# A change to a kernel

A Trainium2 kernel in raw Bass. Each change is traced through the code before it is run; then its result is given, and at the end why.

## The inputs

From the reference program:

~~~python
D_MODEL = 1024
BATCH = 1
SEQ = 512
DEPTH = 1
D_A = 512
HEAD_DIM_A = 128
N_HEADS_A = D_A // HEAD_DIM_A
CHUNK_A = 64
N_HEADS_B = 8
HEAD_DIM_B = 64
D_B = N_HEADS_B * HEAD_DIM_B
IDX_HEADS = 8
IDX_DIM = 64
TOPK_MAX = 256
Q_BLOCK = 128
N_BUCKETS = 32
MAX_DISTANCE = 128
ALPHA = (2 * DEPTH) ** 0.25
BETA = (8 * DEPTH) ** -0.25
LN_EPS = 1e-5
RMS_EPS = 1e-6
SPLITS = [D_A, D_A, D_A, D_A, D_B, D_B, D_B, D_B, IDX_HEADS * IDX_DIM, IDX_DIM, IDX_HEADS, D_MODEL, D_MODEL]
N_IN = sum(SPLITS)
kernel_name = "hgrn2_dsa_gated_hybrid_deepnorm"
_drawn_inputs = setup_inputs
def setup_inputs(seed: int = 0) -> dict:
    key = jax.random.key(seed)
    ks = jax.random.split(key, 12)
    f32 = jnp.float32
    x = jax.random.normal(ks[0], (BATCH, SEQ, D_MODEL), f32)
    w_in = jax.random.normal(ks[1], (DEPTH, D_MODEL, N_IN), f32) * D_MODEL ** -0.5
    b_in = jax.random.normal(ks[2], (DEPTH, N_IN), f32) * 0.02
    w_up_a = jax.random.normal(ks[3], (DEPTH, D_A, D_MODEL), f32) * (D_A ** -0.5) * BETA
    w_up_b = jax.random.normal(ks[4], (DEPTH, D_B, D_MODEL), f32) * (D_B ** -0.5) * BETA
    w_out = jax.random.normal(ks[5], (DEPTH, D_MODEL, D_MODEL), f32) * (D_MODEL ** -0.5) * BETA
    lb_logits = jax.random.normal(ks[6], (DEPTH, D_A), f32) * 0.5
    norm_a_g = 1.0 + 0.02 * jax.random.normal(ks[7], (DEPTH, D_A), f32)
    rel_bias = jax.random.normal(ks[8], (N_BUCKETS, N_HEADS_B), f32) * 0.5
    ln_g = 1.0 + 0.02 * jax.random.normal(ks[9], (DEPTH, D_MODEL), f32)
    ln_b = 0.02 * jax.random.normal(ks[10], (DEPTH, D_MODEL), f32)
    return {"x": x, "w_in": w_in, "b_in": b_in, "w_up_a": w_up_a, "w_up_b": w_up_b, "w_out": w_out,
            "lb_logits": lb_logits, "norm_a_g": norm_a_g, "rel_bias": rel_bias, "ln_g": ln_g, "ln_b": ln_b}
def setup_inputs(seed=0):
    import zlib
    import numpy as np
    out = dict(_drawn_inputs(seed))
    spreads = {}
    factors = {'b_in': 8.0,
     'w_up_b': 2.876,
     'norm_a_g': 8.0,
     'rel_bias': 8.0,
     'ln_g': 2.845,
     'ln_b': 2.92}
    for name, (base, spread) in spreads.items():
        noise = np.random.default_rng([zlib.crc32(name.encode()), seed]).standard_normal(out[name].shape)
        drawn = base * np.exp(spread * noise) if base else spread * noise
        out[name] = __import__('jax').numpy.asarray(drawn.astype(out[name].dtype))
    for name, factor in factors.items():
        out[name] = (out[name] * factor).astype(out[name].dtype)
    return out
~~~

## The kernel

This version passes the check below. Parts that the changes do not touch are left out, as marked.

~~~python
from contextlib import ExitStack
import numpy as np
import concourse.bass as bass
from concourse import mybir
F32 = mybir.dt.float32
F32R = mybir.dt.float32r
I32 = mybir.dt.int32
ALU = mybir.AluOpType
ACT = mybir.ActivationFunctionType
P = 128
D_MODEL, SEQ, DEPTH = 1024, 512, 1
D_A = D_B = 512
HEADS_A, HEADS_B, HEADS_I = 4, 8, 8
TOPK = min(256, SEQ // 4)
BUCKETS, MAX_DISTANCE = 32, 128
ALPHA = (2 * DEPTH) ** 0.25
LN_EPS, RMS_EPS = 1e-5, 1e-6
KT = D_MODEL // P
TB = SEQ // P
UW = 256
QSCALE = 64 ** -0.5
WSCALE = HEADS_I ** -0.5
NEG = -1e30
TAKEN = -3e38
F_FLOOR = -40.0
SEG = 64
NSEG = SEQ // SEG
LEVELS = (64, 32, 16, 8, 4, 2, 1)
UNITS = ["kiwi", "qi0", "qi1", "zb0", "zb1", "za0", "za1", "qb0", "kb0", "vb0", "qb1", "kb1", "vb1",
         "ia0", "ia1", "fa0", "fa1", "qa0", "qa1", "ga0", "ga1", "ga2", "ga3",
         "gb0", "gb1", "up0", "gb2", "up1", "gb3", "up2", "up3"]
NMAIN = len(UNITS)
NOUT = 4
NU = NMAIN + NOUT
COLUMNS = {"qa": 0, "fa": 512, "ia": 1024, "za": 1536, "qb": 2048, "kb": 2560, "vb": 3072, "zb": 3584,
           "qi": 4096, "ki": 4608, "wi": 4672, "ga": 4680, "gb": 5704}
WKI = 64 + HEADS_I
NPROJ = [sum(n != "kiwi" and not n.startswith("up") for n in UNITS[:u]) for u in range(NMAIN + 1)]
DOTS = [(b, h) for b in range(1, TB) for h in range(HEADS_I)]
ITEMS = [(b, 4 * g + h) for g in range(2) for b in range(TB) for h in range(4)]
GROUPS = [(g, b) for g in range(2) for b in range(TB)]
QK0 = len(DOTS)
TREE0 = QK0 + len(ITEMS)
N_CONSTS = 6
T5W = 3 * P
TREE = [("diag", 0), ("diag", 1), ("lv", 0), ("lv", 1), ("128", 0), ("lv", 2),
        ("256", 0), ("lv", 3), ("256", 1), ("lv", 4), ("lv", 5), ("lv", 6)]
NTREE = len(TREE)
Q_DOTS = 4 * 3
Q_ITEM = [39 + 2 * (i // 2) if i < 16 else 55 + 4 * ((i - 16) // 2) // 3 for i in range(len(ITEMS))]
Q_GROUP = [Q_ITEM[4 * n + 3] + 4 for n in range(len(GROUPS))]
Q_PREP = (64, 68)
Q_NEAR = (70, 77)
Q_TREE = (73, 82)
TREE_AT = (0, 0, 1, 1, 2, 2, 3, 3, 4, 4, 5, 6)
Q_MERGE = Q_TREE[1] + 10
LO_DVE = (0, 1) + tuple(range(Q_PREP[0] // 4 + 1, Q_MERGE // 4 + 2))
ROUNDS = TOPK // 8
DMA_SCRATCH, CONST_BYTES, ALIGNED = 4096, 128, 6144
FAR_COPIES = [sum(b >= 2 and h % 4 < 2 for b, h in ITEMS[:i + 1]) for i in range(len(ITEMS))]
def topk_rounds():
    plan = {}
    for b, first, per in ((1, 18, 1.8), (2, 27, 1.8), (3, 36, 1.8)):
        for r in range(ROUNDS):
            plan.setdefault(first + int(r / per), []).append((b, r))
    return plan
def hybrid_kernel(nc, x_t, x_tok, w_units, w_kiwi, b_cols, b_ia, b_vb, lb_cols, g_cols, rel_bias,
                  ln_g, ln_b, one_hot, ident, causal, tree_masks, out):
    with ExitStack() as ctx:
        def sb(name, shape, dt=F32, stack=ctx):
            return stack.enter_context(nc.sbuf_tensor(name, shape, dt))
        def sem(name):
            return ctx.enter_context(nc.semaphore(name))
        sb("align", [P, (ALIGNED - DMA_SCRATCH - CONST_BYTES) // 4])
        x_hi, x_lo = (sb(n, [P, KT, SEQ], F32R) for n in ("x_hi", "x_lo"))
        w_raw = sb("w_raw", [P, 2, KT * UW])
        w_hi, w_lo = (sb(n, [P, 2, KT, UW], F32R) for n in ("w_hi", "w_lo"))
        z_a = sb("z_a", [P, HEADS_A, SEQ])
        z_b = sb("z_b", [P, HEADS_B // 2, SEQ])
        U1 = 78 * 1024 + 512
        with ExitStack() as s:
            k_hi2, k_lo2 = sb("k_hi2", [P, SEQ], F32R, s), sb("k_lo2", [P, SEQ], F32R, s)
            with ExitStack() as s2:
                q_hl = sb("q_hl", [P, HEADS_I, SEQ], F32R, s2)
            q_b, k_b = sb("q_b", [P, 4, SEQ], stack=s), sb("k_b", [P, 4, SEQ], stack=s)
            score = {b: sb(f"score{b}", [P, (b + 1) * P], stack=s) for b in range(1, TB)}
            wi_t = score[TB - 1][64:WKI, :]
            relus = sb("relus", [P, 2, SEQ], stack=s)
            v_b = sb("v_b", [P, TB, D_B], stack=s)
            with ExitStack() as s2:
                kiwi_raw = sb("kiwi_raw", [P, KT, WKI], stack=s2)
                kiwi_hi, kiwi_lo = (sb(n, [P, KT, WKI], F32R, s2) for n in ("kiwi_hi", "kiwi_lo"))
            t5 = sb("t5", [P, HEADS_B, 2 * P], stack=s)
            t5_turned = sb("t5_turned", [P, HEADS_B, 2 * P], stack=s)
            pen = {b: sb(f"pen{b}", [P, (b + 1) * P], stack=s) for b in range(1, TB)}
            logit = sb("logit", [P, 2, SEQ], stack=s)
            prob = sb("prob", [P, 4, SEQ], stack=s)
            prob_t = sb("prob_t", [P, 4, SEQ], stack=s)
        with ExitStack() as s:
            cum = sb("cum", [P, HEADS_A, SEQ], stack=s)
            q_a = sb("q_a", [P, HEADS_A, SEQ], stack=s)
            k_a = sb("k_a", [P, HEADS_A, SEQ], stack=s)
            reset = sb("reset", [P, SEQ], stack=s)
            far_f = sb("far_f", [P, 4, 2, 4], stack=s)
            far_g = sb("far_g", [P, 2, NSEG], stack=s)
            sb("to_v_b", [P, 640 - 48], stack=s)
            q_c = sb("q_c", [P, 2, 2, SEQ // 2], stack=s)
            square = sb("square", [P, 2, SEQ], stack=s)
            q_r, k_l = sb("q_r", [P, 2, SEQ], stack=s), sb("k_l", [P, 2, SEQ], stack=s)
            dec = sb("dec", [P, 2, 2 * SEQ], stack=s)
            with ExitStack() as s2:
                dec_1, log_1 = (sb(n, [P, 2, 2 * SEQ], stack=s2) for n in ("dec_1", "log_1"))
            att = sb("att", [P, 2, TB, SEQ], stack=s)
            far = sb("far", [P, 4, 2, SEQ // 2], stack=s)
        with ExitStack() as s:
            o_hi, o_lo = (sb(n, [P, 8, SEQ], F32R, s) for n in ("o_hi", "o_lo"))
            m_hi, m_lo = (sb(n, [P, KT, SEQ], F32R, s) for n in ("m_hi", "m_lo"))
            g_b = sb("g_b", [P, 4, SEQ], stack=s)
            mix = sb("mix", [P, 2, SEQ], stack=s)
        with ExitStack() as s:
            y_sb = sb("y_sb", [P, TB, D_MODEL], stack=s)
        sb("over", [P, U1 // 4])
        with ExitStack() as s:
            v_a = sb("v_a", [P, TB, D_A], stack=s)
            gate_a = sb("gate_a", [P, KT, SEQ], stack=s)
        with ExitStack() as s:
            hot_sb, table = sb("hot_sb", [BUCKETS, T5W], stack=s), sb("table", [HEADS_B, T5W], stack=s)
            rel_sb = sb("rel_sb", [BUCKETS, HEADS_B], stack=s)
            sb("under", [P, 2048 - 2 * T5W - HEADS_B], stack=s)
            x_raw = sb("x_raw", [P, KT, SEQ], stack=s)
        with ExitStack() as s:
            ln_gb = sb("ln_gb", [P, 2, D_MODEL], stack=s)
            x_res = sb("x_res", [P, TB, D_MODEL], stack=s)
        sb("over_2", [P, 6 * 1024])
        k_c = sb("k_c", [P, 2, 2 * SEQ])
        id_sb = sb("id_sb", [P, P])
        causal_sb = sb("causal_sb", [P, P])
        ones_sb = sb("ones_sb", [P, P])
        masks_sb = sb("masks_sb", [P, len(LEVELS) - 2, 64], I32)
        bias = sb("bias", [P, 2 * NMAIN])
        bias_q = sb("bias_q", [P, 2 * NMAIN])
        bias_ia, bias_vb = sb("bias_ia", [P, D_A]), sb("bias_vb", [P, D_B])
        w_idx = sb("w_idx", [P, TB, HEADS_I])
        lb = sb("lb", [P, 7, HEADS_A])
        g_a = sb("g_a", [P, HEADS_A])
        eps = sb("eps", [P, 2])
        best8 = sb("best8", [P, 8])
        nmax = sb("nmax", [P, 4])
        prob_sum, prob_rcp = sb("prob_sum", [P, 4]), sb("prob_rcp", [P, 4])
        stats, aggr, rstd = sb("stats", [P, TB, 2, 6]), sb("aggr", [P, TB, 2]), sb("rstd", [P, TB, 2])
        ps = [ctx.enter_context(nc.psum_tensor(f"bank{i}", [P, 512], F32)) for i in range(8)]
        proj_bank, log_bank, turn_bank, out_bank = ps[0:2], ps[2:4], ps[4:6], ps[6:8]
        kiwi_bank = out_bank[0]
        up_bank = log_bank + turn_bank
        y_bank = [out_bank + proj_bank, log_bank + turn_bank]
        t5_row = nc.dram_tensor("t5_row", [HEADS_B, T5W], F32).ap()
        x_in = [sem(f"x_in{k}") for k in range(KT)]
        w_in = [[sem(f"w_in{j}_{a}") for a in range(2)] for j in range(2)]
        early_in = sem("early_in")
        k_hi_done, q_hi_done, wi_done, kiwi_out, k_twice = (
            sem(n) for n in ("k_hi_done", "q_hi_done", "wi_done", "kiwi_out", "k_twice"))
        kiwi_in, wi_turned = sem("kiwi_in"), sem("wi_turned")
        consts_in, table_in, row_out, t5_in = sem("consts_in"), sem("table_in"), sem("row_out"), sem("t5_in")
        t5_done, logit_far = sem("t5_done"), sem("logit_far")
        ln_in = sem("ln_in")
        res_in = [sem(f"res_in{t}") for t in range(TB)]
        y_out = sem("y_out")
        table_full, table_done = sem("table_full"), sem("table_done")
        pool_set, bias_q_done = sem("pool_set"), sem("bias_q_done")
        lb_step, lb_exp, lb_log, dve_step = (sem(n) for n in ("lb_step", "lb_exp", "lb_log", "dve_step"))
        x_hi_done, x_lo_done = sem("x_hi_done"), sem("x_lo_done")
        hi_done, lo_done, lo_dve = sem("hi_done"), sem("lo_done"), sem("lo_dve")
        part_done = sem("part_done")
        proj_out = [sem(f"proj_out{j}") for j in range(2)]
        log_full, log_out = sem("log_full"), [sem(f"log_out{j}") for j in range(2)]
        turn_full, turn_out = sem("turn_full"), [sem(f"turn_out{j}") for j in range(2)]
        pv_done, recur_done = sem("pv_done"), sem("recur_done")
        out_out = [sem(f"out_out{j}") for j in range(2)]
        up_out = [sem(f"up_out{j}") for j in range(4)]
        w_idx_done, relu_used, pen_done = sem("w_idx_done"), sem("relu_used"), sem("pen_done")
        logit_pre, exp_done, rcp_done, norm_done = (sem(n) for n in ("logit_pre", "exp_done", "rcp_done", "norm_done"))
        z_sig, gate_a_done = sem("z_sig"), sem("gate_a_done")
        f_dve, f_act, cum_done, k_done = (sem(n) for n in ("forget_dve", "forget_act", "cum_done", "k_done"))
        seg_decay, rl_done, near_done = sem("seg_decay"), sem("rl_done"), sem("near_done")
        reset_set, far_done = sem("reset_set"), sem("far_done")
        dist_end, dist_pool, dist_dve = sem("dist_end"), sem("dist_pool"), sem("dist_dve")
        fac_done, qk_done = sem("fac_done"), sem("qk_done")
        sq_done, rms_done, branch_a = (sem(n) for n in ("sq_done", "rms_done", "branch_a"))
        o_hi_done, o_lo_done = sem("o_hi_done"), sem("o_lo_done")
        mix_done, m_hi_done, m_lo_done = (sem(n) for n in ("mix_done", "m_hi_done", "m_lo_done"))
        y_full, y_aggr = sem("y_full"), sem("y_aggr")
        ln_log, ln_rstd, y_done = sem("ln_log"), sem("ln_rstd"), sem("y_done")
        rounds = topk_rounds()
        def unit_width(u):
            return WKI if u < NMAIN and UNITS[u] == "kiwi" else UW
        def raw(u):
            return kiwi_raw if u == 0 else w_raw[:, u % 2, :].rearrange("p (k n) -> p k n", k=KT)
        def split_target(u, kiwi, over_x, ring):
            if u == 0:
                return kiwi
            if NMAIN <= u < NMAIN + 2:
                c = (u - NMAIN) * UW
                return over_x[:, :, c:c + UW]
            return ring[:, u % 2, :, :]
        def wait_split_target(eng, u):
            gb3, up2, up3 = (UNITS.index(n) for n in ("gb3", "up2", "up3"))
            last = {NMAIN: gb3, NMAIN + 1: gb3, NMAIN + 2: up2, NMAIN + 3: up3}.get(u, u - 2)
            if last >= 1:
                eng.wait_ge(part_done, parts(last, 1))
        def parts(u, i):
            return 2 * u + i if u else 1
        def wait_lo(eng, u, n):
            if u in LO_DVE:
                eng.wait_ge(lo_dve, 4 * LO_DVE.index(u) + n)
            else:
                eng.wait_ge(lo_done, 4 * (u - sum(d < u for d in LO_DVE)) + n)
        def wait_proj_out(eng, name, i):
            eng.wait_ge(proj_out[i], NPROJ[UNITS.index(name)] + 1)
        def wait_log_out(eng, idx):
            eng.wait_ge(log_out[idx % 2], idx // 2 + 1)
        def wait_turn_out(eng, idx):
            eng.wait_ge(turn_out[idx % 2], idx // 2 + 1)
        def wait_tree_out(eng, p):
            wait_log_out(eng, TREE0 + NTREE * (p + 1) - 2)
            wait_log_out(eng, TREE0 + NTREE * (p + 1) - 1)
        def wait_lvl_multiplied(eng, p, lv):
            eng.wait_ge(log_full, TREE0 + NTREE * p + TREE.index(("lv", lv)) + 1)
        def items_at(q):
            return [i for i in range(len(ITEMS)) if Q_ITEM[i] == q]
        def groups_at(q):
            return [n for n in range(len(GROUPS)) if Q_GROUP[n] == q]
        def rows(h):
            return slice(64 * (h % 2), 64 * (h % 2) + 64)
        def queries(b):
            return slice(b * P, b * P + P)
        def tree_at(q):
            return [(p, n) for p in range(2) for n in range(NTREE) if Q_TREE[p] + TREE_AT[n] == q]
        def flat(ap):
            return ap.rearrange("p a t -> p (a t)")
        def groups(tile, h):
            return tile.rearrange("p (n w) -> p n w", w=2 * h)
        def strided(base, dims):
            return bass.AP(base.tensor, base.offset, [list(base.ap[0])] + dims)
        def forget_tiles(p):
            return (dec_1, log_1) if p else (dec, k_c)
        def att_blocks(a, h=None):
            step = SEQ + P
            if h is None:
                return strided(att[:, a, 0, 0:P], [[step, TB], [1, P]])
            return strided(att[:, a, 0, h:P], [[step, TB], [2 * h, 64 // h], [1, h]])
        def z_part(n):
            return (z_b if n < 4 else z_a)[:, n % 4, :]
        def wait_dist(eng, p, lv):
            if lv % 2:
                eng.wait_ge(dist_dve, 3 * p + lv // 2 + 1)
            else:
                eng.wait_ge(dist_pool, 3 * p + lv // 2)
        def part_out_at(q):
            u, i = (q // 4 - 1, 1) if q % 4 == 0 else (q // 4, 0)
            if u < 0 or q % 2 or not UNITS[u][2:].isdigit():
                return None
            return UNITS[u][:2], 2 * int(UNITS[u][2]) + i
        def merged_at(q):
            part = part_out_at(q)
            return part[1] if part and part[0] == "up" else None
        def level_distance(engine, p, lv):
            h = LEVELS[lv]
            c = groups(flat(cum[:, 2 * p:2 * p + 2, :]), h)
            return engine.tensor_tensor(groups(dec[:, lv % 2, :], h), c,
                                        c[:, :, h - 1:h].broadcast_to([P, 2 * SEQ // (2 * h), 2 * h]), ALU.subtract)
        block = ctx.enter_context(nc.Block())
        @block.sync
        def _(sp):
            def load_half(u, a):
                c = slice(a * KT // 2 * UW, (a + 1) * KT // 2 * UW)
                sp.dma_start(w_raw[:, u % 2, c], w_units[u - 1][:, c]).then_inc(w_in[u % 2][a], 16)
            for k in range(KT):
                sp.dma_start(x_raw[:, k, :], x_t[:, k, :]).then_inc(x_in[k], 16)
                if k == 1:
                    load_half(1, 0)
                if k == 4:
                    load_half(1, 1)
            for u in range(2, NU):
                if u >= 3:
                    wait_lo(sp, u - 2, 4)
                for a in range(2):
                    load_half(u, a)
                if u == 3:
                    sp.wait_ge(table_done, 1)
                    sp.dma_start(t5_row, table[:]).then_inc(row_out, 16)
                if u == 5:
                    sp.wait_ge(row_out, 16)
                    slid = bass.AP(t5_row.tensor, t5_row.offset, [[1, P], [T5W, HEADS_B], [1, 2 * P]])
                    sp.dma_start(t5_turned[:], slid).then_inc(t5_in, 16)
            sp.wait_ge(recur_done, HEADS_A)
            sp.dma_start(ln_gb[:, 0, :], ln_g.partition_broadcast(P)).then_inc(ln_in, 16)
            sp.dma_start(ln_gb[:, 1, :], ln_b.partition_broadcast(P)).then_inc(ln_in, 16)
            sp.wait_ge(mix_done, KT)
            for t in range(TB):
                sp.dma_start(x_res[:, t, :], x_tok[t]).then_inc(res_in[t], 16)
            for t in range(TB):
                for half in range(2):
                    c = slice(half * 512, half * 512 + 512)
                    sp.wait_ge(y_done, 2 * t + half + 1)
                    sp.dma_start(out[t][:, c], y_sb[:, t, c]).then_inc(y_out, 16)
            sp.wait_ge(y_out, 16 * 2 * TB)
        @block.tensor
        def _(pe):
            def split_product(dst, a_hi, a_lo, b_hi, b_lo, first, last):
                nc.tensor.matmul(dst, a_hi, b_hi, start=first, stop=False)
                nc.tensor.matmul(dst, a_hi, b_lo, start=False, stop=False)
                return nc.tensor.matmul(dst, a_lo, b_hi, start=False, stop=last)
            def wait_piece(u, k):
                if k % 2 == 0:
                    wait_lo(pe, u, k // 2 + 1)
                if u == 0:
                    pe.wait_ge(x_lo_done, k + 1)
            def wait_bank(u, i):
                if NPROJ[u]:
                    pe.wait_ge(proj_out[i], NPROJ[u])
            def quarter_f(u, i, j):
                if j == 0:
                    wait_bank(u, i)
                c = slice(i * P, i * P + P)
                for k in range(4 * j, 4 * j + 4):
                    if i == 0:
                        wait_piece(u, k)
                    mm = split_product(proj_bank[i][:], w_hi[:, u % 2, k, c], w_lo[:, u % 2, k, c],
                                       x_hi[:, k, :], x_lo[:, k, :], k == 0, k == KT - 1)
                if j == 1:
                    mm.then_inc(part_done, 1)
            def opening():
                def kiwi(k):
                    wait_piece(0, k)
                    return split_product(kiwi_bank[0:WKI, :], kiwi_hi[:, k, :], kiwi_lo[:, k, :],
                                         x_hi[:, k, :], x_lo[:, k, :], k == 0, k == KT - 1)
                def first_qi(i, k):
                    wait_piece(1, k)
                    c = slice(i * P, i * P + P)
                    return split_product(proj_bank[i][:], w_hi[:, 1, k, c], w_lo[:, 1, k, c],
                                         x_hi[:, k, :], x_lo[:, k, :], k == 0, k == KT - 1)
                for k in range(3):
                    kiwi(k)
                for k in range(KT // 2):
                    if k == 2:
                        kiwi(3)
                    first_qi(0, k)
                    first_qi(1, k)
                for k in range(KT // 2, KT):
                    done = kiwi(k)
                    if k < KT - 1:
                        first_qi(0, k)
                done.then_inc(part_done, 1)
                first_qi(0, KT - 1).then_inc(part_done, 1)
                for k in range(KT // 2, KT):
                    done = first_qi(1, k)
                done.then_inc(part_done, 1)
            def quarter_t(u, i, j):
                if j == 0:
                    wait_bank(u, i)
                tk = queries(2 * i + j)
                for k in range(KT):
                    if i == 0 and j == 0:
                        wait_piece(u, k)
                    mm = split_product(proj_bank[i][:, j * UW:(j + 1) * UW], x_hi[:, k, tk], x_lo[:, k, tk],
                                       w_hi[:, u % 2, k, :], w_lo[:, u % 2, k, :], k == 0, k == KT - 1)
                if j == 1:
                    mm.then_inc(part_done, 1)
            def turn_wi():
                pe.wait_ge(wi_done, 1)
                pe.wait_ge(early_in, 32)
                for t in range(TB):
                    mm = nc.tensor.transpose(turn_bank[0][:, t * HEADS_I:(t + 1) * HEADS_I], wi_t[:, queries(t)],
                                             id_sb[64:WKI, 64:WKI])
                mm.then_inc(wi_turned, 1)
            def quarter_up(u, i, j):
                fill = 2 * (2 * int(UNITS[u][2]) + i) + j
                if fill < 2:
                    wait_log_out(pe, TREE0 + 2 * NTREE - 2 + fill)
                    pe.wait_ge(o_hi_done, 2 * (j + 1))
                    pe.wait_ge(o_lo_done, 2 * (j + 1))
                elif fill < 4:
                    wait_turn_out(pe, len(ITEMS) + HEADS_A - 4 + fill)
                else:
                    pe.wait_ge(up_out[fill % 4], fill // 4)
                c = slice(i * P, i * P + P)
                for k in range(4 * j, 4 * j + 4):
                    if i == 0:
                        wait_piece(u, k)
                    mm = split_product(up_bank[fill % 4][:], w_hi[:, u % 2, k, c], w_lo[:, u % 2, k, c],
                                       o_hi[:, k, :], o_lo[:, k, :], k % 4 == 0, k % 4 == 3)
                if j == 1:
                    mm.then_inc(part_done, 1)
            def log_slot(idx):
                if idx >= 2:
                    wait_log_out(pe, idx - 2)
                return log_bank[idx % 2]
            def dots(i):
                b, h = DOTS[i]
                dst = log_slot(i)
                if i == 0:
                    for name in ("qi0", "qi1"):
                        wait_proj_out(pe, name, 0)
                        wait_proj_out(pe, name, 1)
                    pe.wait_ge(k_twice, 2)
                n = (b + 1) * P
                nc.tensor.matmul(dst[:, 0:n], q_hl[:, h, queries(b)], k_hi2[:, 0:n], start=True, stop=False)
                nc.tensor.matmul(dst[:, 0:n], q_hl[:, h, queries(b)], k_lo2[:, 0:n],
                                 start=False, stop=True).then_inc(log_full, 1)
            def scores(i):
                b, h = ITEMS[i]
                dst = log_slot(QK0 + i)
                if b == 0 and h % 2 == 0:
                    wait_proj_out(pe, f"qb{h // 4}", h // 2 % 2)
                    wait_proj_out(pe, f"kb{h // 4}", h // 2 % 2)
                n = (b + 1) * P
                nc.tensor.matmul(dst[:, 0:n], q_b[rows(h), h // 2, queries(b)], k_b[rows(h), h // 2, 0:n],
                                 start=True, stop=True).then_inc(log_full, 1)
            def turn_probs(i):
                b, h = ITEMS[i]
                pe.wait_ge(norm_done, i + 1)
                if i >= 2:
                    wait_turn_out(pe, i - 2)
                for c in range(b + 1):
                    mm = nc.tensor.transpose(turn_bank[i % 2][:, queries(c)], prob[:, i % 4, queries(c)], id_sb[:])
                mm.then_inc(turn_full, 1)
            def attend(i):
                b, h = ITEMS[i]
                n = i // 4
                wait_turn_out(pe, i)
                wait_turn_out(pe, i + 1)
                if b == 0 and h % 4 == 0:
                    wait_proj_out(pe, f"vb{h // 4}", 0)
                    wait_proj_out(pe, f"vb{h // 4}", 1)
                if h % 4 == 0 and n >= 2:
                    pe.wait_ge(out_out[n % 2], n // 2)
                for c in range(b + 1):
                    for e in range(2):
                        mm = nc.tensor.matmul(out_bank[n % 2][rows(e), queries(h % 4 // 2)],
                                              v_b[:, c, (h + e) * 64:(h + e) * 64 + 64],
                                              prob_t[:, (i + e) % 4, queries(c)], start=(c == 0), stop=(c == b),
                                              skip_group_check=True)
                        if c == b:
                            mm.then_inc(pv_done, 1)
            def tree(p, n):
                kind, m = TREE[n]
                idx = TREE0 + NTREE * p + n
                dst = log_slot(idx)
                if kind == "diag":
                    pe.wait_ge(k_done, 2 * (p + 1))
                    for t in range(TB):
                        mm = nc.tensor.matmul(dst[:, queries(t)], k_a[:, 2 * p + m, queries(t)],
                                              q_a[:, 2 * p + m, queries(t)], start=True, stop=True)
                elif kind == "lv":
                    if m == 0:
                        pe.wait_ge(near_done, 2 * p + 2)
                    else:
                        pe.wait_ge(qk_done, 2 * (6 * p + m))
                    for a in range(2):
                        for t in range(TB):
                            c = (a * TB + t) * 64
                            if m == 0:
                                parts = ((k_l[:, a, t * P:t * P + 64], q_r[:, a, t * P + 64:t * P + P], 0, 0),)
                            else:
                                key = k_c[:, (m - 1) % 2, a * SEQ + t * P:a * SEQ + t * P + P]
                                query = q_c[:, (m - 1) % 2, a, t * 64:t * 64 + 64]
                                parts = ((key, query, 0, 0),)
                                if m == 1:
                                    parts = ((key[:, 0:32], query[:, 0:32], 0, 0),
                                             (key[:, 64:96], query[:, 32:64], 64, 32))
                            for keys, later, row, col in parts:
                                mm = nc.tensor.matmul(dst[row:row + keys.shape[-1], c + col:c + col + later.shape[-1]],
                                                      keys, later, start=True, stop=True)
                elif kind == "128":
                    pe.wait_ge(far_done, 6 * p + 4)
                    for a in range(2):
                        for t in range(2):
                            mm = nc.tensor.matmul(dst[:, queries(2 * a + t)], far[:, 0, a, queries(t)],
                                                  far[:, 1, a, queries(t)], start=True, stop=True)
                else:
                    pe.wait_ge(far_done, 6 * p + 6)
                    for t in range(2):
                        mm = nc.tensor.matmul(dst[:, t * 256:t * 256 + 256], far[:, 2, m, queries(t)],
                                              far[:, 3, m, :], start=True, stop=True)
                mm.then_inc(log_full, 1)
            def recur(h):
                bank = out_bank[h % 2]
                pe.wait_ge(out_out[h % 2], len(GROUPS) // 2 + h // 2)
                wait_tree_out(pe, h // 2)
                if h == 0:
                    wait_proj_out(pe, "ia1", 0)
                    wait_proj_out(pe, "ia1", 1)
                for s in range(TB):
                    mm = nc.tensor.matmul(bank[:, s * P:SEQ], v_a[:, s, queries(h)], att[:, h % 2, s, s * P:SEQ],
                                          start=(s == 0), stop=(s == TB - 1), skip_group_check=True)
                mm.then_inc(recur_done, 1)
            def mean_square(h):
                i = len(ITEMS) + h
                pe.wait_ge(sq_done, h + 1)
                wait_turn_out(pe, i - 2)
                nc.tensor.matmul(turn_bank[i % 2][:], ones_sb[:], square[:, h % 2, :], start=True,
                                 stop=True).then_inc(turn_full, 1)
            def side(q):
                if q == 8:
                    turn_wi()
                for i in range(2 * (q - Q_DOTS), 2 * (q - Q_DOTS) + 2):
                    if 0 <= i < len(DOTS):
                        dots(i)
                for i in items_at(q - 3)[::2]:
                    attend(i)
                for i in items_at(q - 2):
                    turn_probs(i)
                for i in items_at(q):
                    scores(i)
                for p, n in tree_at(q):
                    tree(p, n)
                for h in range(HEADS_A):
                    if q == Q_TREE[h // 2] + 8:
                        recur(h)
                    if q == Q_TREE[h // 2] + 9:
                        mean_square(h)
            def t5_table():
                pe.wait_ge(table_in, 32)
                pe.wait_ge(w_idx_done, 1)
                nc.tensor.matmul(turn_bank[0][0:HEADS_B, 0:T5W], rel_sb[:], hot_sb[:], start=True,
                                 stop=True).then_inc(table_full, 1)
            opening()
            for u, name in list(enumerate(UNITS))[2:]:
                for q in range(4):
                    i, j = q // 2, q % 2
                    if name.startswith("up"):
                        quarter_up(u, i, j)
                    elif name[:2] in ("vb", "ia"):
                        quarter_t(u, i, j)
                    else:
                        quarter_f(u, i, j)
                    if (u, q) == (2, 1):
                        t5_table()
                        pe.wait_ge(pool_set, 1)
                    side(4 * u + q)
            for half in range(2):
                wait_lo(pe, NMAIN + 2 * half + 1, 4)
                for t in range(TB):
                    bank = y_bank[half][t]
                    if half == 0 and t < 2:
                        pe.wait_ge(out_out[t], len(GROUPS) // 2 + 2)
                    elif half == 0:
                        pe.wait_ge(proj_out[t - 2], NPROJ[NMAIN])
                    else:
                        pe.wait_ge(up_out[t], 2 * KT // 4)
                    for k in range(KT):
                        if half == 0 and t == 0:
                            pe.wait_ge(m_lo_done, k + 1)
                        m = m_hi[:, k, queries(t)], m_lo[:, k, queries(t)]
                        if half == 0:
                            mm = split_product(bank[:], *m, x_hi[:, k, :], x_lo[:, k, :], k == 0, k == KT - 1)
                        else:
                            mm = split_product(bank[:].rearrange("p (s n) -> p s n", s=2), *m,
                                               w_hi[:, :, k, :], w_lo[:, :, k, :], k == 0, k == KT - 1)
                    mm.then_inc(y_full, 1)
        @block.scalar
        def _(act):
            def round_tiles(u, k):
                nc.scalar.activation(split_target(u, kiwi_hi, x_hi, w_hi)[:, k, :], raw(u)[:, k, :],
                                     ACT.Copy).then_inc(hi_done, 1)
            def split_hi(u, a):
                if u == 0:
                    act.wait_ge(kiwi_in, 16)
                else:
                    act.wait_ge(w_in[u % 2][a], 16 * (u // 2 + u % 2))
                if a == 0:
                    wait_split_target(act, u)
                round_tiles(u, slice(4 * a, 4 * a + 4))
            def round_x(k):
                act.wait_ge(x_in[k], 16)
                nc.scalar.activation(x_hi[:, k, :], x_raw[:, k, :], ACT.Copy).then_inc(x_hi_done, 1)
            def leave_bank(u, i):
                name = UNITS[u]
                kind = name[:2]
                if kind in ("vb", "ia", "up") or (name == "kiwi" and i == 1):
                    return
                act.wait_ge(part_done, parts(u, i))
                tile = 0 if name == "kiwi" else 2 * int(name[2]) + i
                c = 2 * u + i
                func, b_col, scale = ACT.Identity, bias[:, c:c + 1], 1.0
                if kind == "ki":
                    nc.scalar.activation(k_hi2[0:64, :], kiwi_bank[0:64, :], ACT.Identity,
                                         bias=bias[0:64, c:c + 1]).then_inc(k_hi_done, 1)
                    nc.scalar.activation(wi_t, kiwi_bank[64:WKI, :], ACT.Identity,
                                         bias=bias[64:WKI, c:c + 1]).then_inc(wi_done, 1)
                    return
                elif kind == "qi":
                    for h in (2 * tile, 2 * tile + 1):
                        nc.scalar.activation(q_hl[rows(h), h, :], proj_bank[i][rows(h), :], ACT.Identity,
                                             bias=bias[rows(h), c:c + 1]).then_inc(q_hi_done, 1)
                    return
                elif kind == "qb":
                    dst, b_col, scale = q_b[:, tile, :], bias_q[:, c:c + 1], QSCALE
                    act.wait_ge(bias_q_done, 1)
                elif kind == "kb":
                    dst = k_b[:, tile, :]
                elif kind in ("zb", "za"):
                    n = 2 * (u - UNITS.index("zb0")) + i
                    if n == 0:
                        act.wait_ge(x_lo_done, KT)
                    nc.scalar.activation(gate_a[:, n, :], proj_bank[i][:], ACT.Sigmoid, bias=b_col).then_inc(z_sig, 1)
                    return
                elif kind in ("fa", "qa"):
                    dst = (cum if kind == "fa" else q_a)[:, tile, :]
                    if name == "fa0" and i == 0:
                        act.wait_ge(pen_done, TB - 1)
                elif kind == "ga":
                    dst = gate_a[:, tile, :]
                    if tile == 0:
                        wait_proj_out(act, "za1", 0)
                        wait_proj_out(act, "za1", 1)
                else:
                    dst, func = g_b[:, tile % 4, :], ACT.Sigmoid
                    if tile == 0:
                        act.wait_ge(branch_a, HEADS_A)
                    elif tile >= 4:
                        act.wait_ge(mix_done, tile - 3)
                nc.scalar.activation(dst, proj_bank[i][:], func, bias=b_col, scale=scale).then_inc(proj_out[i], 1)
            def relu(i):
                b, h = DOTS[i]
                act.wait_ge(log_full, i + 1)
                if i >= 2:
                    act.wait_ge(relu_used, i - 1)
                n = (b + 1) * P
                nc.scalar.activation(relus[:, i % 2, 0:n], log_bank[i % 2][:, 0:n], ACT.Relu,
                                     scale=QSCALE).then_inc(log_out[i % 2], 1)
            def softmax_exp(i):
                b, h = ITEMS[i]
                wait_log_out(act, QK0 + i)
                if i >= 4:
                    act.wait_ge(rcp_done, i // 2 - 1)
                n = (b + 1) * P
                nc.scalar.activation(prob[:, i % 4, 0:n], prob[:, i % 4, 0:n], ACT.Exp,
                                     bias=nmax[:, i % 4:i % 4 + 1], scale=-1.0,
                                     accum_out=prob_sum[:, i % 4:i % 4 + 1]).then_inc(exp_done, 1)
            def normalise(i):
                act.wait_ge(rcp_done, i // 2 + 1)
                n = (ITEMS[i][0] + 1) * P
                nc.scalar.activation(prob[:, i % 4, 0:n], prob[:, i % 4, 0:n], ACT.Copy,
                                     scale=prob_rcp[:, i % 4:i % 4 + 1]).then_inc(norm_done, 1)
            def forget(p, n):
                d, log_sig = forget_tiles(p)
                act.wait_ge(f_dve, 4 * p + (1, 1, 2, 2, 4)[n])
                if n in (1, 3):
                    act.wait_ge(f_act, 5 * p + (1, 0, 3)[n - 1])
                if n == 0:
# ... lines 652 to 685 left out
            def level_factors(p, lv):
                wait_dist(act, p, lv)
                h = LEVELS[lv]
                v = groups(dec[:, lv % 2, :], h)
                nc.scalar.activation(v[:, :, h:2 * h], v[:, :, h:2 * h], ACT.Exp).then_inc(fac_done, 1)
                nc.scalar.activation(v[:, :, 0:h], v[:, :, 0:h], ACT.Exp, scale=-1.0).then_inc(fac_done, 1)
# ... lines 692 to 716 left out
            def squares(h):
                act.wait_ge(recur_done, h + 1)
                if h >= 2:
                    act.wait_ge(branch_a, h - 1)
                nc.scalar.activation(square[:, h % 2, :], out_bank[h % 2][:], ACT.Square).then_inc(sq_done, 1)
            def inverse_rms(h):
                i = len(ITEMS) + h
                act.wait_ge(turn_full, i + 1)
                nc.scalar.activation(square[:, h % 2, :], turn_bank[i % 2][:], ACT.Ln,
                                     bias=eps[:, 0:1]).then_inc(turn_out[i % 2], 1)
                wait_turn_out(act, i)
                nc.scalar.activation(square[:, h % 2, :], square[:, h % 2, :], ACT.Exp,
                                     scale=-0.5).then_inc(rms_done, 1)
            def round_merged(m):
                act.wait_ge(mix_done, m + 1)
                nc.scalar.activation(m_hi[:, m, :], mix[:, m % 2, :], ACT.Copy).then_inc(m_hi_done, 1)
            def side(q):
# ... lines 734 to 740 left out
                for p in range(2):
# ... lines 742 to 748 left out
                    if at == 2:
                        forget(p, 4)
                    if q == Q_NEAR[p] - 1:
                        near_factors(p)
                for p in range(2):
# ... lines 754 to 831 left out
        def _(dve):
            steps = [0]
            def link(ins):
                steps[0] += 1
                ins.then_inc(dve_step, 1)
                dve.wait_ge(dve_step, steps[0])
            def split_x(k):
                dve.wait_ge(x_hi_done, k + 1)
                nc.vector.tensor_tensor(x_lo[:, k, :], x_raw[:, k, :], x_hi[:, k, :].bitcast(F32),
                                        ALU.subtract).then_inc(x_lo_done, 1)
            def lower_bound():
                nc.vector.tensor_tensor(lb[:, 1, :], lb[:, 0, :], lb[:, 0, :], ALU.subtract).then_inc(lb_step, 1)
                dve.wait_ge(lb_exp, 1)
                nc.vector.reciprocal(lb[:, 3, :], lb[:, 2, :]).then_inc(lb_step, 1)
                dve.wait_ge(lb_step, 2)
                nc.vector.tensor_tensor(lb[:, 4, :], lb[:, 2, :], lb[:, 3, :], ALU.mult).then_inc(lb_step, 1)
                dve.wait_ge(lb_step, 3)
                nc.vector.tensor_tensor(lb[:, 5, :], lb[:, 4, :], lb[:, 4, :], ALU.subtract).then_inc(lb_step, 1)
                dve.wait_ge(lb_step, 4)
            def turn_t5(h):
                dve.wait_ge(t5_in, 16)
                src = t5_turned[:, h:h + 4, 2 * P - 1:2 * P]
                nc.vector.tensor_copy(t5[:, h:h + 4, :], strided(src, [[2 * P, 4], [-1, 2 * P]])).then_inc(t5_done, 1)
# ... lines 855 to 890 left out
            def scale_w():
                dve.wait_ge(wi_turned, 1)
                nc.vector.tensor_scalar(
                    w_idx[:], turn_bank[0][:, 0:TB * HEADS_I].rearrange("p (t h) -> p t h", t=TB),
                    WSCALE, None, ALU.mult).then_inc(w_idx_done, 1)
# ... lines 896 to 914 left out
            def topk_round(b, r):
                link(nc.vector.max(best8[:], score[b][:]))
                link(nc.vector.match_replace(score[b][:], best8[:], score[b][:], TAKEN))
                if r == ROUNDS - 1:
                    nc.vector.tensor_scalar(pen[b][:], score[b][:], TAKEN, NEG, ALU.not_equal,
                                            ALU.mult).then_inc(pen_done, 1)
            def move_probs(i):
                b, h = ITEMS[i]
                dve.wait_ge(turn_full, i + 1)
                if i >= 4:
                    dve.wait_ge(pv_done, i - 3)
                n = (b + 1) * P
                nc.vector.tensor_copy(prob_t[:, i % 4, 0:n], turn_bank[i % 2][:, 0:n]).then_inc(turn_out[i % 2], 1)
# ... lines 928 to 940 left out
            def invert_sums(i):
                dve.wait_ge(exp_done, i + 2)
                if i >= 4:
                    dve.wait_ge(norm_done, i - 2)
                pair = slice(i % 4, i % 4 + 2)
                nc.vector.reciprocal(prob_rcp[:, pair], prob_sum[:, pair]).then_inc(rcp_done, 1)
            def gate_group(n):
                g, b = GROUPS[n]
                dve.wait_ge(pv_done, 4 * n + 4)
                if n == 0:
                    for name in ("zb0", "zb1"):
                        wait_proj_out(dve, name, 0)
                        wait_proj_out(dve, name, 1)
                z = z_b[:, 2 * g:2 * g + 2, queries(b)]
                nc.vector.tensor_tensor(z, out_bank[n % 2][:, 0:2 * P].rearrange("p (c t) -> p c t", c=2), z,
                                        ALU.mult).then_inc(out_out[n % 2], 1)
# ... lines 957 to 982 left out
            def near_products(p):
                dve.wait_ge(rl_done, 2 * p + 2)
                dve.wait_ge(k_done, 2 * (p + 1))
                wait_proj_out(dve, f"qa{p}", 0)
                wait_proj_out(dve, f"qa{p}", 1)
                nc.vector.tensor_tensor(q_r[:], q_r[:], q_a[:, 2 * p:2 * p + 2, :], ALU.mult).then_inc(near_done, 1)
                nc.vector.tensor_tensor(k_l[:], k_l[:], k_a[:, 2 * p:2 * p + 2, :], ALU.mult).then_inc(near_done, 1)
            def far_factors(p):
                dve.wait_ge(seg_decay, 5 * (p + 1))
                for dst, x, y in ((far_f[:, 2, :, 1:2], far_f[:, 2, :, 2:3], far_g[:, :, 2:3]),
                                  (far_f[:, 3, :, 2:3], far_f[:, 3, :, 1:2], far_g[:, :, 5:6]),
                                  (far_f[:, 2, :, 0:1], far_f[:, 2, :, 1:2], far_g[:, :, 1:2]),
                                  (far_f[:, 3, :, 3:4], far_f[:, 3, :, 2:3], far_g[:, :, 6:7])):
                    link(nc.vector.tensor_tensor(dst, x, y, ALU.mult))
            def far_products_128(p):
                dve.wait_ge(near_done, 2 * p + 2)
                if p:
                    dve.wait_ge(log_full, TREE0 + NTREE)
                for kind, (src, quad0) in enumerate(((k_l, 0), (q_r, 2))):
                    for a in range(2):
                        s4 = src[:, a, :].rearrange("p (b s t) -> p b s t", b=2, t=SEG)[:, :, quad0:quad0 + 2, :]
                        f4 = far_f[:, kind, a, :].rearrange("p (b s) -> p b s", b=2)
                        nc.vector.tensor_tensor(far[:, kind, a, :].rearrange("p (b s t) -> p b s t", b=2, t=SEG), s4,
                                                f4.unsqueeze(3).broadcast_to([P, 2, 2, SEG]),
                                                ALU.mult).then_inc(far_done, 1)
            def far_products_256(p):
                for kind, (src, half) in enumerate(((k_l, 0), (q_r, 256)), 2):
                    s4 = src[:, :, half:half + 256].rearrange("p a (s t) -> p a s t", t=SEG)
                    nc.vector.tensor_tensor(far[:, kind, :, :].rearrange("p a (s t) -> p a s t", t=SEG), s4,
                                            far_f[:, kind, :, :].unsqueeze(3).broadcast_to([P, 2, 4, SEG]),
                                            ALU.mult).then_inc(far_done, 1)
            def distance(p, lv):
                if lv > 1:
                    dve.wait_ge(qk_done, 2 * (6 * p + lv - 2))
                level_distance(nc.vector, p, lv).then_inc(dist_dve, 1)
# ... lines 1018 to 1055 left out
            def link_level(p, lv):
                wait_log_out(dve, TREE0 + NTREE * p + TREE.index(("lv", lv - 1)))
            def gate_branch_a(h):
                dve.wait_ge(rms_done, h + 1)
                for name in ("za0", "za1"):
                    wait_proj_out(dve, name, 0)
                    wait_proj_out(dve, name, 1)
                root = square[:, h % 2, :]
                nc.vector.tensor_tensor(root, out_bank[h % 2][:], root, ALU.mult).then_inc(out_out[h % 2], 1)
                dve.wait_ge(out_out[h % 2], len(GROUPS) // 2 + h // 2 + 1)
                nc.vector.scalar_tensor_tensor(out=z_a[:, h, :], in0=root, scalar=g_a[:, h:h + 1], in1=z_a[:, h, :],
                                               op0=ALU.mult, op1=ALU.mult).then_inc(branch_a, 1)
            def split_lo(u, j):
                dve.wait_ge(hi_done, 2 * u + j // 2 + 1)
                k = slice(2 * j, 2 * j + 2)
                nc.vector.tensor_tensor(split_target(u, kiwi_lo, x_lo, w_lo)[:, k, :], raw(u)[:, k, :],
                                        split_target(u, kiwi_hi, x_hi, w_hi)[:, k, :].bitcast(F32),
                                        ALU.subtract).then_inc(lo_dve, 1)
            def split_branches(j):
                z = z_a if j < 2 else z_b
                dve.wait_ge(branch_a, HEADS_A)
                dve.wait_ge(o_hi_done, j + 1)
                nc.vector.tensor_tensor(flat(o_lo[:, 2 * j:2 * j + 2, :]), flat(z[:, 2 * j % 4:2 * j % 4 + 2, :]),
                                        flat(o_hi[:, 2 * j:2 * j + 2, :]).bitcast(F32),
                                        ALU.subtract).then_inc(o_lo_done, 1)
# ... lines 1081 to 1098 left out
            def residual(t, half):
                c = slice(half * 512, half * 512 + 512)
                dve.wait_ge(y_full, TB * half + t + 1)
                dve.wait_ge(res_in[t], 16)
                link(nc.vector.scalar_tensor_tensor(out=y_sb[:, t, c], in0=x_res[:, t, c], scalar=ALPHA,
                                                    in1=y_bank[half][t][:], op0=ALU.mult, op1=ALU.add))
                link(nc.vector.bn_stats(stats[:, t, half, :], y_sb[:, t, c]))
            def side(q):
# ... lines 1107 to 1129 left out
                for p in range(2):
                    if q in (Q_PREP[p], Q_PREP[p] + 1, Q_PREP[p] + 2):
                        forget(p, q - Q_PREP[p])
                    if q == Q_NEAR[p]:
                        near_products(p)
                    if q == Q_NEAR[p] + 1:
                        far_factors(p)
                for p in range(2):
# ... lines 1138 to 1214 left out
        def _(pool):
# ... lines 1216 to 1218 left out
            def split_lo(u, j):
                pool.wait_ge(hi_done, 2 * u + j // 2 + 1)
                k = slice(2 * j, 2 * j + 2)
                nc.gpsimd.tensor_tensor(split_target(u, kiwi_lo, x_lo, w_lo)[:, k, :], raw(u)[:, k, :],
                                        split_target(u, kiwi_hi, x_hi, w_hi)[:, k, :].bitcast(F32),
                                        ALU.subtract).then_inc(lo_done, 1)
# ... lines 1225 to 1240 left out
            def make_reset():
                pool.wait_ge(pen_done, TB - 1)
                nc.gpsimd.memset(far_f[:], 1.0).then_inc(reset_set, 1)
                nc.gpsimd.memset(reset[:], 1.0).then_inc(reset_set, 1)
                pool.wait_ge(reset_set, 2)
                nc.gpsimd.memset(reset[:, 0:SEQ:SEG], 0.0).then_inc(reset_set, 1)
            def end_distance(p):
                pool.wait_ge(cum_done, 2 * (p + 1))
                if p:
                    pool.wait_ge(far_done, 6)
                    wait_lvl_multiplied(pool, 0, 0)
                c = flat(cum[:, 2 * p:2 * p + 2, :]).rearrange("p (s t) -> p s t", t=SEG)
                nc.gpsimd.tensor_tensor(flat(k_l[:]).rearrange("p (s t) -> p s t", t=SEG),
                                        c[:, :, SEG - 1:SEG].broadcast_to([P, 2 * NSEG, SEG]), c,
                                        ALU.subtract).then_inc(dist_end, 1)
            def distance(p, lv):
                if lv == 2 and p == 0:
                    pool.wait_ge(cum_done, 2)
                elif lv == 2:
                    pool.wait_ge(qk_done, 12)
                else:
                    pool.wait_ge(qk_done, 2 * (6 * p + lv - 2))
                level_distance(nc.gpsimd, p, lv).then_inc(dist_pool, 1)
            def side(q):
# ... lines 1265 to 1277 left out
                for p in range(2):
                    if q == Q_NEAR[p] - 1:
                        end_distance(p)
                    at = q - Q_TREE[p]
# ... lines 1282 to 1292 left out
def t5_one_hot():
    d = np.arange(T5W) - (P - 1)
    exact = BUCKETS // 2
    large = exact + (np.log(np.maximum(d, 1).astype(np.float32) / np.float32(exact))
                     / np.float32(np.log(MAX_DISTANCE / exact)) * (BUCKETS - exact)).astype(np.int32)
    bucket = np.where(d < exact, np.maximum(d, 0), np.minimum(large, BUCKETS - 1))
    hot = np.zeros((BUCKETS, T5W), np.float32)
    hot[bucket, np.arange(T5W)] += 1.0
    hot[BUCKETS - 1] -= 1.0
    return hot
def tree_level_masks():
    key, n = np.arange(P)[:, None], np.arange(64)[None, :]
    return np.stack([(key // (2 * h) == n // h) & (key % (2 * h) < h) for h in LEVELS[2:]], 1).astype(np.int32)
def kernel(**inputs):
# ... lines 1307 to 1310 left out
    def unit(rows_by_tile):
        return rows_by_tile.reshape(KT, P, -1).transpose(1, 0, 2).reshape(P, -1)
# ... lines 1313 to 1340 left out
    args = [nc.dram_tensor(f"in_{k}", v.shape, mybir.dt.from_np(v.dtype), kind="ExternalInput").ap()
            for k, v in arrays.items()]
    out = nc.dram_tensor("out_0", (TB, P, D_MODEL), F32, kind="ExternalOutput").ap()
# ... lines 1344 to 1347 left out
~~~

## The check

Each version is built for the chip and then run in the instruction-level simulator with its race detector on. The run must end, and the outputs must be finite and agree with the reference within bounds. A version can fail by a data race, a semaphore race, a deadlock, NaN or inf, wrong values, a read of memory that it has not written, or a refusal by the build. The simulator fills memory that was never written with NaN and refuses most reads of bytes that still belong to an earlier tile.

## Change 1, to the kernel above

~~~diff
--- before.py
+++ after.py
@@ -50,7 +50,7 @@
 Q_ITEM = [39 + 2 * (i // 2) if i < 16 else 55 + 4 * ((i - 16) // 2) // 3 for i in range(len(ITEMS))]
 Q_GROUP = [Q_ITEM[4 * n + 3] + 4 for n in range(len(GROUPS))]
 Q_PREP = (64, 68)
-Q_NEAR = (70, 77)
+Q_NEAR = (72, 77)
 Q_TREE = (73, 82)
 TREE_AT = (0, 0, 1, 1, 2, 2, 3, 3, 4, 4, 5, 6)
 Q_MERGE = Q_TREE[1] + 10
~~~

### Trace

1. The diff has one hunk. `Q_NEAR = (70, 77)` becomes `(72, 77)`. For p=0, ACT `near_factors` and Pool `end_distance` (at `Q_NEAR[p] - 1`) move from q=69 to 71. DVE `near_products` moves from 70 to 72 and `far_factors` from 71 to 73. The buffers are `k_l`, `q_r`, `far_f`, `far_g`, `cum`; the semaphores are `dist_end`, `rl_done`, `seg_decay`, `near_done`. No shape, address, bank or count changes, and p=1 keeps 76, 77, 78.

2. Pool: does `end_distance(0)` still have its input? It runs `pool.wait_ge(cum_done, 2 * (p + 1))`, that is 2, then reads `cum[:, 0:2]` and writes `k_l`. `forget(0, ...)` on DVE sits at q=64, 65, 66, so the producers stay two more trips ahead. `distance(0, 2)` carries its own `pool.wait_ge(cum_done, 2)`, so it borrows nothing from `end_distance`. That closes the Pool read of `cum`.

3. ACT: `near_factors` is left out in its body. Its consumers show that it raises `rl_done` by 2 and `seg_decay` by 5 per p. At q=71 it follows `forget(1, 4)`, which `if at == 2` probably puts at q=70 (the line that sets `at` is left out). Previously it preceded that call. `forget(1)` uses `dec_1` and `log_1`, while `near_factors(0)` must feed `q_r`, `k_l` and the far tiles. `forget_tiles(1)` returns neither of those, so no shared tile appears between the swapped calls.

4. DVE, q=72: `near_products(0)` waits `rl_done` 2, `k_done` 2 and both `qa0` banks, then multiplies `q_r` and `k_l`, raising `near_done` to 1 and 2. PE reads these in `tree(0, ("lv", 0))`; `TREE_AT[2]` is 1, so that is q=74, behind `pe.wait_ge(near_done, 2 * p + 2)`. The slack falls from four trips to two, and the order rests on the semaphore. The diagonal products at q=73 wait only `k_done` and read `k_a` and `q_a`; these do not depend on the move.

5. DVE, q=73: is `far_f` complete before its readers? `far_factors(0)` waits `seg_decay` 5 and links four multiplications that write kinds 2 and 3. Then `far_products_128(0)` reads kinds 0 and 1, and `far_products_256(0)` reads kinds 2 and 3. Neither waits `seg_decay`; `far_products_256(0)` leans on the queue position after `far_factors` and on its links. The calls are in left-out lines. The loop holding `far_factors` ends before the next `for p in range(2)`, so a call in that later loop at q=73 or beyond keeps the order. PE needs `far_done` 4 at q=75 (`TREE_AT[4]` = 2) and 6 at q=76. A call of `far_products_256(0)` at q=72 would come too early, and no printed line places it there.

6. `distance(0, 1)` writes `dec[:, 1, :]` and waits nothing when lv is 1. `dec` was the forget tile of p=0, and the `k_done` wait in `near_products` could be what releases it. If the distance call is at q=72 in the later loop, it still follows `near_products`; at q=71 it would now precede it. Its place is left out, so this remains the open exposure, undecided by printed lines.

7. Can the engines lock? DVE at 72 needs ACT at 71, which needs Pool at 71, which needs `cum_done` 2 from the q=64 to 66 preparation. PE at 74 needs DVE at 72; PE at 75 needs `far_done`. Level factors of odd levels on ACT wait `dist_dve`. If the distance is queued behind `near_products`, that in turn needs only the `near_factors` call; with `level_factors` in the later ACT loop at q=71 or after, no cycle forms.

8. Does p=1 meet an unfinished p=0? `end_distance(1)` at q=76 waits `far_done` 6 and `wait_lvl_multiplied(pool, 0, 0)`, so `k_l` is overwritten only after its DVE and PE readers. `near_factors(1)` also comes at 76, with a left-out body; `rl_done` 4 and `seg_decay` 10 keep their totals. Every printed counter is raised in the same order as before, so no wait is met by a different increment.

9. Weighing: the riskiest accesses are the unguarded `dec` write in `distance(0, 1)` and the `far_f` reads. The `far_f` reads would show as a data race if a left-out call lies ahead of the moved step. The printed producers and consumers stay ordered by `dist_end`, `rl_done`, `near_done`, `seg_decay` and `far_done`, with `pe.wait_ge(near_done, 2 * p + 2)` closing the tightest one. A pass is the moderate forecast.

Verdict before the run: it passes the check (chance of passing: 57 in 100).

### Result

The version failed with a data race.

~~~text
RaceCondition: Single-core race (core 0)
READ(q_a) without proper synchronization with prior op WRITE(q_a) which is Activation instruction #200, but this READ is only synchronized with Activation instructions through #190.
Prior Instruction I-3393 : ACT Activation wait:S[part_done]>=35 out=[dt.float32@q_a_set+512:[[2048, 128], [1, 512]]] in=[dt.float32@bank1_set:[[512, 128], [1, 512]], dt.float32@bias_set+35:[[62, 128], [1, 1]], 1, 0] func=ActivationFunctionType.Identity  update:S[proj_out1]++1
Current Instruction I-1797 :  PE Matmult wait:S[k_done]>=2 out=[dt.float32@bank3_set:[[512, 128], [1, 128]]] in=[dt.float32@q_a_set+512:[[2048, 128], [1, 128]], dt.float32@k_a_set+512:[[2048, 128], [1, 128]]] start_tensor_calc=True stop_tensor_calc=True tile_size=(128, 128) tile_position=(0, 0) 
Prior Instruction Traceback:
  File
~~~

## Trying a fix

The message is cut after `File`. PE I-1797 reads `q_a[:, 1, :]` into bank3, which is `tree(0, 1)`, kind `diag`. ACT I-3393 writes that tile from bank1 after `part_done` 35, which is `parts(17, 1)` for `qa0`, and raises `proj_out1`. The diagonal waits only for `k_done`. At q=72 `wait_bank(18, 0)` covers tile 0; `wait_bank(18, 1)`, which would cover tile 1, comes at q=74, after the diagonal at q=73. DVE `near_products(0)` waits for both banks. At q=70 it likely preceded a DVE signal that PE awaited, such as `lo_dve`; `Q_NEAR = (72, 77)` removed that indirect order, contrary to step 4. The reader needs its own `proj_out` wait, independent of queue placement. One line serves both pairs: unit `qa{p}`, bank `m`.

~~~diff
--- before.py
+++ after.py
@@ -448,4 +448,5 @@
                 dst = log_slot(idx)
                 if kind == "diag":
+                    wait_proj_out(pe, f"qa{p}", m)
                     pe.wait_ge(k_done, 2 * (p + 1))
                     for t in range(TB):
~~~

The new wait asks for `NPROJ[17] + 1` on `proj_out1`, raised by the named write, so the diagonal read is ordered. PE finished the product that ACT needs at q=71, and `wait_bank(18, 1)` demands the same count at q=74, so a cycle is unlikely. No count or space total changes. The remaining risk is a second fault in left-out level or far products that also leaned on the earlier `near_products`; a pass remains more likely. Chance of passing: 77 in 100.

The patched version passed the check.

The run confirms that the wait on `proj_out` orders the diagonal's read of `q_a` and that no second fault follows in the check; the patched version was not run on a chip. It does not confirm `lo_dve` as the earlier carrier, a guess at left-out lines. The diagonal does not wait only for `k_done`, as the try and step 4 have it: `log_slot` also waits on `log_out` for its bank, which does not cover this write of `q_a`. The patch cures the fault and keeps `Q_NEAR`. For m=0 of p=0, and for both m of p=1, the wait repeats `wait_bank`. PE's `side`, before `tree(p, n)`, would do too.

## Why change 1 failed

A reader on another engine needs a wait of its own that covers the write, or one inherited from another engine in time. Before the change the diagonal had only the inherited kind, through DVE's earlier `near_products(0)`; which signal carried it is inferred. The Trainium skill's architecture page says engines run in parallel and synchronise only through semaphores, so a chip could read stale `q_a` too; not run.

The trace in hindsight. Step 4 met the faulty access and dismissed it: the diagonal products "wait only `k_done` and read `k_a` and `q_a`; these do not depend on the move". No writer of `q_a` was sought, and `k_done` was taken as sufficient. The wait for "both `qa0` banks", which step 4 itself listed, was the moved synchronisation.

Step 8's claim that counters keep their order did not test which waits other engines inherit. Step 9 therefore claimed too much in saying that the printed producers and consumers stay ordered. Its two suspects, the `dec` write and the `far_f` reads, were not reported. The patched version keeps those lines and positions and passed, so its run shows no race there. Step 1's list was already too short: `near_products` also reads `q_a` and `k_a` and waits on `proj_out` and `k_done`, and none of these is listed. Step 7 repeats the gap where it says that `near_products` "needs only the `near_factors` call": the call also needs `k_done` and both `qa0` banks. The counts in steps 1 and 4 stand.

To carry over. When a change delays a call that contains semaphore waits, list what each wait covered and check that every other read or write that must follow the covered access, on any engine, comes after a wait on its own engine or still inherits one through a signal raised after the call's new place.
